# A change to a kernel

A Trainium2 kernel in Tile for eight cores. Each change is traced through the code before it is run; then its result is given, and at the end why.

## The inputs

From the reference program:

~~~python
D_MODEL = 1024
BATCH = 1
SEQ = 1024
DEPTH = 1
DEC_BATCH = 1
DEC_SEQ = 256
PAST_LEN = 128
D_CONV = D_MODEL
CONV_WIDTH = 3
D_MLSTM = D_MODEL
N_MLSTM_HEADS = 4
HEAD_DIM = D_MLSTM // N_MLSTM_HEADS
CHUNK = 128
N_GATE_SLOTS = 4
D_IN = 4 * D_CONV + 5 * D_MLSTM + N_GATE_SLOTS * N_MLSTM_HEADS + 2 * D_MODEL
EPS = 1e-6
NEG_BIG = -1e30
kernel_name = "hybrid_conv_mlstm_bidir_encoder"
_drawn_inputs = setup_float32
def setup_float32(seed: int = 0) -> dict:
    key = jax.random.key(0)
    ks = jax.random.split(key, 20)
    f32 = jnp.float32
    D = D_MODEL
    nrm = lambda k, shape, s: jax.random.normal(k, shape, f32) * s
    forget_base = 3.0 + jnp.linspace(0.0, 3.0, N_MLSTM_HEADS, dtype=f32)
    b_gates = jnp.stack([
        nrm(ks[0], (DEPTH, N_MLSTM_HEADS), 0.1),
        forget_base + nrm(ks[1], (DEPTH, N_MLSTM_HEADS), 0.1),
        nrm(ks[2], (DEPTH, N_MLSTM_HEADS), 0.1),
        forget_base + nrm(ks[3], (DEPTH, N_MLSTM_HEADS), 0.1),
    ], axis=1)
    return {
        "x_prompt": nrm(ks[4], (BATCH, SEQ, D), 1.0),
        "x_sample": nrm(ks[5], (DEC_BATCH, DEC_SEQ, D), 1.0),
        "c_prompt": nrm(ks[6], (BATCH, D), 1.0),
        "c_sample": nrm(ks[7], (DEC_BATCH, D), 1.0),
        "w_ada": nrm(ks[8], (DEPTH, D, 3 * D), 0.1 * D ** -0.5),
        "b_ada": nrm(ks[9], (DEPTH, 3 * D), 0.02),
        "norm_g": 1.0 + nrm(ks[10], (DEPTH, D), 0.02),
        "w_in": nrm(ks[11], (DEPTH, D, D_IN), D ** -0.5),
        "b_gates": b_gates,
        "conv_w": nrm(ks[12], (DEPTH, CONV_WIDTH, D_CONV), CONV_WIDTH ** -0.5),
        "conv_b": nrm(ks[13], (DEPTH, D_CONV), 0.02),
        "mh_norm_g": 1.0 + nrm(ks[14], (DEPTH, D_MLSTM), 0.02),
        "w_proj_conv": nrm(ks[15], (DEPTH, D_CONV, D), D_CONV ** -0.5),
        "w_proj_mlstm": nrm(ks[16], (DEPTH, D_MLSTM, D), D_MLSTM ** -0.5),
        "w_out": nrm(ks[17], (DEPTH, D, D), D ** -0.5),
        "final_norm_g": 1.0 + nrm(ks[18], (D,), 0.02),
    }
def setup_float32(seed=0):
    import zlib
    import numpy as np
    out = dict(_drawn_inputs(seed))
    spreads = {}
    factors = {'b_ada': 6.929,
     'norm_g': 8.0,
     'b_gates': 4.101,
     'conv_b': 172.109,
     'mh_norm_g': 200.0,
     'w_proj_mlstm': 3.117,
     'final_norm_g': 22.149}
    for name, (base, spread) in spreads.items():
        noise = np.random.default_rng([zlib.crc32(name.encode()), seed]).standard_normal(out[name].shape)
        drawn = base * np.exp(spread * noise) if base else spread * noise
        out[name] = jnp.asarray(drawn.astype(out[name].dtype))
    for name, factor in factors.items():
        out[name] = (out[name] * factor).astype(out[name].dtype)
    return out
def setup_inputs():
    return {k: jnp.asarray(v).astype(jnp.bfloat16) for k, v in setup_float32(0).items()}
~~~

## The kernel

This version passes the check below. Parts that the changes do not touch are left out, as marked.

~~~python
import numpy as np
import concourse.bass as bass
import concourse.tile as tile
from concourse import mybir
from concourse.replica_groups import get_cc_xor_peer_info
BF = mybir.dt.bfloat16
F16 = mybir.dt.float16
F32 = mybir.dt.float32
ALU = mybir.AluOpType
ACT = mybir.ActivationFunctionType
AX = mybir.AxisListType
EPS = 1e-6
NEG = -1.0e30
NCH = 14
G8 = [list(range(8))]
ALLAX = ("core_a", "core_b", "hbm")
def input_shard_spec():
    return {
        "w_ada": (None, None, ALLAX),
        "b_ada": (None, ALLAX),
    }
def _tables():
# ... lines 23 to 32 left out
    for p in range(8):
# ... lines 34 to 36 left out
        core[p, :, 3] = 16.0 * (1 - p // 4)
    return const, ident.astype(np.float16), sel, core
def kernel(tc, ins, outs):
    nc = tc.nc
# ... lines 41 to 45 left out
    V, S, PE, GP, SP = nc.vector, nc.scalar, nc.tensor, nc.gpsimd, nc.sync
    x_p, x_s = ins["x_prompt"], ins["x_sample"]
    w_in = ins["w_in"]
    COL = dict(cb=0, cc=1024, cx=2048, cz=3072, q=4096, k=5120, v=6144, o=7168, mz=8192)
    GPRE, GMERGE = 9216, 9232
# ... lines 51 to 54 left out
    ):
        def pmm(shape, dt=F32, name="mm"):
            return ps.tile(shape, dt, tag="mm", bufs=6, name=name)
        def ptr(shape, dt=F32, name="tr"):
            return ps.tile(shape, dt, tag="tr", bufs=2, name=name)
        ET = mybir.EngineType
        order = tc.manual_schedule(engines={ET.PE, ET.DVE, ET.Activation, ET.SP, ET.Pool})
        order.__enter__()
        wada = sb.tile([128, 8, 384], BF, name="wada", tag="wadagm")
        cT = sb.tile([128, 2, 8], BF, name="cT")
        S.dma_start(out=cT[:, 0, :], in_=ins["c_prompt"][0, :].rearrange("(p j) -> p j", j=8))
        S.dma_start(out=cT[:, 1, :], in_=ins["c_sample"][0, :].rearrange("(p j) -> p j", j=8))
        S.preload_act_table_set("natural_log_exp_and_others")
        badar = sb.tile([1, 384], BF, name="badar")
        SP.dma_start(out=badar[:], in_=ins["b_ada"][:, :])
        ng8 = sb.tile([8, 128], BF, name="ng8")
        SP.dma_start(out=ng8[:], in_=ins["norm_g"][0, :].rearrange("(i p) -> i p", p=128))
        SP.dma_start(out=wada[:], in_=ins["w_ada"][0].rearrange("(p j) c -> p j c", j=8))
        identh = sb.tile([128, 128], F16, name="identh")
        SP.dma_start(out=identh[:], in_=identh_d[:, :])
        def pvec(name, src, n, dt=BF):
            t_ = sb.tile([128, n], dt, name=name)
            GP.dma_start(out=t_[:], in_=src)
            return t_
        wg16 = sb.tile([128, 8, 16], BF, name="wg16")
        GP.dma_start(out=wg16[:], in_=w_in[0, :, GPRE:GPRE + 16].rearrange("(k p) c -> p k c", p=128))
        bg = sb.tile([128, 16], BF, name="bg")
        GP.dma_start(out=bg[:], in_=ins["b_gates"].rearrange("o a b -> o (a b)").to_broadcast([128, 16]))
        pid = nc.partition_id()
        hh = pid % 4
        rr = pid // 4
        wvg = sb.tile([128, 8, 260], BF, name="wvg", tag="wch", bufs=NCH)
        xt = []
        for tb in range(5):
            if tb == 4:
                S.dma_start(out=wvg[:, :, 0:256], in_=w_in[0, :, bass.ds(hh * 256 + COL["v"], 256)].rearrange("(k p) c -> p k c", p=128))
            t_ = sb.tile([128, 1024], BF, name=f"x{tb}", tag=f"x{tb}")
            src = x_p[0, bass.ds(rr * 512 + tb * 128, 128), :] if tb < 4 else x_s[0, bass.ds(rr * 128, 128), :]
            S.dma_start(out=t_[:], in_=src)
            xt.append(t_)
        ss = sb.tile([128, 6], F32, name="ss")
        V.memset(ss[:], 1024.0)
        epsc = sb.tile([128, 1], F32, name="epsc")
        V.memset(epsc[:], EPS)
        vt = sb.tile([128, 5, 257], BF, name="vt")
        V.memset(vt[:, :, 256:257], 1.0)
        onesf = sb.tile([128, 128], F32, name="onesf")
        V.memset(onesf[:], 1.0)
        onesr = sb.tile([2, 1], F32, name="onesr")
        V.memset(onesr[:], 1.0)
        onesb = sb.tile([128, 1], BF, name="onesb")
        V.memset(onesb[:], 1.0)
        onesr2 = sb.tile([1, 2], BF, name="onesr2")
        V.memset(onesr2[:], 1.0)
        identb = sb.tile([128, 128], BF, name="identb")
        V.tensor_copy(out=identb[:], in_=identh[:])
        ngb = sb.tile([128, 8], F32, name="ngb")
        hv = V.partition_id() % 4
        pmod = ptr([128, 3, 2], name="pmod")
        png = ptr([128, 8], name="png")
        PE.matmul(png[:], lhsT=ng8[:], rhs=identb[0:8, 0:8], start=True, stop=True)
        V.tensor_copy(out=ngb[:], in_=png[:])
        for i in range(3):
            for j in range(8):
                PE.matmul(pmod[:, i, :], lhsT=wada[:, j, i * 128:(i + 1) * 128], rhs=cT[:, :, j], start=(j == 0), stop=False)
            PE.matmul(pmod[:, i, :], lhsT=badar[:, i * 128:(i + 1) * 128], rhs=onesr2[:], start=False, stop=True)
        mymod = sb.tile([128, 6], F32, name="mymod")
        modi = V.tensor_copy(out=mymod[:].rearrange("p (i c) -> p i c", c=2), in_=pmod[:])
        allmod = sb.tile([128, 8, 6], F32, name="allmod")
# ... lines 124 to 126 left out
        def gated(eng, out, in_):
            i_ = eng.dma_start(out=out, in_=in_)
            tc.add_manual_dep(i_.ins, modi.ins.name, mybir.DependencyInfo(mybir.DependencyClass.Sync, mybir.DependencyReason.DATA), reason="after the modulation send")
            return i_
        def wchunk(name):
            return sb.tile([128, 8, 260], BF, name=name, tag="wch", bufs=NCH)
        def wload(name, src, gate_=False):
            t_ = wchunk(name)
            (gated if gate_ else SP.dma_start)(*((SP,) if gate_ else ()), out=t_[:, :, 0:256], in_=src.rearrange("(k p) c -> p k c", p=128))
            return t_
        def wcols(name, off):
            return wload(name, w_in[0, :, bass.ds(hh * 256 + off, 256)], True)
        wkk = wcols("wk", COL["k"])
        xh = sb.tile([2, 1024], BF, name="xh", tag="xhs")
        gated(SP, xh[0:1, :], x_p[0, bass.ds(512 - rr, 1), :])
        gated(SP, xh[1:2, :], x_s[0, bass.ds(128 - rr, 1), :])
        const = sb.tile([128, 640], F32, name="const")
        gated(SP, const[:], const_d[:, :])
        identf = const[:, 0:128]
        ident2 = identf[0:2, 0:2]
        wq = wcols("wq", COL["q"])
        sel = sb.tile([2, 256], F32, name="sel")
        gated(SP, sel[:], sel_d[:, :])
        u01 = sb.tile([128, 4], F32, name="u01")
        gated(SP, u01[:], core_d[bass.ds(pid, 1), :, :].rearrange("o p c -> (o p) c"))
        wmz = wcols("wmz", COL["mz"])
        wo = wcols("wo", COL["o"])
        wcc = wcols("wcc", COL["cc"])
        wcx = wcols("wcx", COL["cx"])
        wcb = wcols("wcb", COL["cb"])
        wcz = wcols("wcz", COL["cz"])
        cw = sb.tile([128, 2, 3], BF, name="cw")
        for i in range(3):
            gated(GP, cw[:, :, i], ins["conv_w"][0, i, bass.ds(hh * 256, 256)].rearrange("(b p) -> p b", p=128))
        cbias = sb.tile([128, 2], BF, name="cbias")
        gated(GP, cbias[:], ins["conv_b"][0, bass.ds(hh * 256, 256)].rearrange("(b p) -> p b", p=128))
        mhg = sb.tile([128, 2], BF, name="mhg")
        gated(GP, mhg[:], ins["mh_norm_g"][0, bass.ds(hh * 256, 256)].rearrange("(b p) -> p b", p=128))
        fgc = sb.tile([128, 8], BF, name="fgc")
        gated(GP, fgc[:], ins["final_norm_g"].rearrange("(i p) -> p i", p=128))
        wm = [wload(f"wm{i}", w_in[0, :, GMERGE + 256 * i:GMERGE + 256 * (i + 1)]) for i in range(8)]
        wpm = [wload(f"wpm{i}", ins["w_proj_mlstm"][0, :, 256 * i:256 * (i + 1)]) for i in range(4)]
        wpc = [wload(f"wpc{i}", ins["w_proj_conv"][0, :, 256 * i:256 * (i + 1)]) for i in range(4)]
        wou = [wload(f"wou{i}", ins["w_out"][0, :, 256 * i:256 * (i + 1)]) for i in range(4)]
        mhalf = sb.tile([128, 5], F32, name="mhalf")
        GP.memset(mhalf[:], -0.5)
        rstd = sb.tile([128, 6], F32, name="rstd")
        sqj = sb.tile([128, 1024], BF, name="sqj", tag="sqj")
        sqv = sb.tile([128, 1024], BF, name="sqv", tag="u")
        xn = [None] * 6
        hT = sb.tile([128, 8, 642], F16, name="hT")
        warm = pmm([128, 384], name="warm")
        ptp = [pmm([128, 2, 512], F16, name="ptp") for _ in range(4)]
        pts = [ptr([128, 4, 128], F16, name="pts") for _ in range(2)]
        def sumsq(tb, on_v):
            np_ = 128 if tb < 5 else 2
            xx = xt[tb] if tb < 5 else xh
            if on_v:
                return V.scalar_tensor_tensor(out=sqv[0:np_, :], in0=xx[:], scalar=1.0, in1=xx[:], op0=ALU.mult, op1=ALU.mult, accum_out=ss[0:np_, tb:tb + 1])
            return S.activation(out=sqj[0:np_, :], in_=xx[:], func=ACT.Square, accum_out=ss[0:np_, tb:tb + 1])
        def rstds(g0, g1):
            S.activation(out=rstd[:, g0:g1], in_=ss[:, g0:g1], func=ACT.Ln, scale=1.0 / 1024, bias=epsc[:, 0:1])
            S.activation(out=rstd[:, g0:g1], in_=rstd[:, g0:g1], func=ACT.Exp, scale=-0.5)
        def normed(tb, dst, on_v=True):
            np_ = 128 if tb < 5 else 2
            xx = xt[tb] if tb < 5 else xh
            xn[tb] = xx[:].bitcast(F16)
            if on_v:
                V.tensor_scalar(out=xn[tb], in0=xx[:], scalar1=rstd[0:np_, tb:tb + 1], scalar2=None, op0=ALU.mult)
            else:
                S.activation(out=xn[tb], in_=xx[:], func=ACT.Copy, scale=rstd[0:np_, tb:tb + 1])
            if dst is not None:
                turned(tb, dst)
        def turned(tb, dst):
            np_ = 128 if tb < 5 else 2
            for k in range(8):
                PE.transpose(dst(tb, k), xn[tb][:, k * 128:(k + 1) * 128], identh[0:np_, 0:np_])
        def warmup(n):
            for _ in range(n):
                PE.matmul(warm[:], lhsT=identb[:], rhs=wada[:, 0, :], start=True, stop=True)
        dstp = lambda tb_, k: ptp[k // 2][:, k % 2, tb_ * 128:(tb_ + 1) * 128]
        warmup(8)
        sumsq(0, False)
        sumsq(1, False)
        sumsq(2, True)
        rstds(0, 2)
        sumsq(3, False)
        normed(0, dstp)
        normed(1, dstp)
        rstds(2, 4)
        sumsq(4, False)
        rstds(4, 5)
        V.tensor_copy(out=wvg[:, :, 256:260], in_=wg16[:].rearrange("p k (s h) -> p k s h", h=4)[:, :, :, bass.ds(hv, 1)].rearrange("p k s o -> p k (s o)"))
        bg4 = sb.tile([128, 4], F32, name="bg4")
        V.tensor_copy(out=bg4[:], in_=bg[:].rearrange("p (s h) -> p s h", h=4)[:, :, bass.ds(hv, 1)].rearrange("p s o -> p (s o)"))
        modv = allmod[:].rearrange("p r (i c) -> p (r i) c", c=2)
        gs = sb.tile([128, 2, 8], F32, name="gs")
        for c in range(2):
            V.scalar_tensor_tensor(out=gs[:, c, :], in0=modv[:, 8:16, c], scalar=1.0, in1=ngb[:], op0=ALU.add, op1=ALU.mult)
        shp = modv[:, 0:8, :]
        def evict(c, k, a, b, src, on_v):
            if on_v:
                V.tensor_scalar(out=hT[:, k, a:b], in0=src, scalar1=gs[:, c, k:k + 1], scalar2=shp[:, k, c:c + 1], op0=ALU.mult, op1=ALU.add)
            else:
                S.activation(out=hT[:, k, a:b], in_=src, func=ACT.Identity, scale=gs[:, c, k:k + 1], bias=shp[:, k, c:c + 1])
        normed(2, dstp)
        normed(3, dstp)
        KORD = (0, 6, 1, 7, 2, 5, 3, 4)
        for k in KORD:
            evict(0, k, 0, 512, ptp[k // 2][:, k % 2, :], k < 5)
            if k == 1:
                normed(4, None)
        pvs = [pmm([128, 260], name="pv") for _ in range(2)]
        for k in KORD:
            for tb in range(2):
                PE.matmul(pvs[tb][:], lhsT=hT[:, k, tb * 128:(tb + 1) * 128], rhs=wvg[:, k, :], start=(k == KORD[0]), stop=(k == KORD[-1]))
            if k == 7:
                turned(4, lambda tb_, k_: pts[k_ // 4][:, k_ % 4, :])
        xoT = sb.tile([128, 8, 160], F16, name="xoT")
        for k2 in range(4):
            V.tensor_copy(out=xoT[:, 2 * k2:2 * k2 + 2, 0:128], in_=ptp[k2][:, :, bass.ds(hv * 128, 128)])
        for k in range(8):
            evict(1, k, 512, 640, pts[k // 4][:, k % 4, :], k < 4)
        for k4 in range(2):
            V.tensor_copy(out=xoT[:, 4 * k4:4 * k4 + 4, 128:160], in_=pts[k4][:, :, bass.ds(hv * 32, 32)])
        gate = sb.tile([128, 2, 8], F32, name="gate")
        V.tensor_copy(out=gate[:].rearrange("p c k -> p k c"), in_=modv[:, 16:24, :])
        hown = sb.tile([128, 8, 160], F16, name="hown")
        gph = GP.partition_id() % 4
        rown = sb.tile([128, 2], F32, name="rown")
        GP.tensor_copy(out=rown[:, 0:1], in_=rstd[:, bass.ds(gph, 1)])
        GP.tensor_copy(out=rown[:, 1:2], in_=rstd[:, 4:5])
        rhl = sb.tile([128, 2, 2], BF, name="rhl")
        GP.tensor_copy(out=rhl[:, 0, :], in_=rown[:])
        GP.tensor_tensor(out=rhl[:, 1, :], in0=rown[:], in1=rhl[:, 0, :], op=ALU.subtract)
        GP.tensor_copy(out=hown[:, :, 0:128], in_=hT[:, :, bass.ds(gph * 128, 128)])
        GP.tensor_copy(out=hown[:, :, 128:160], in_=hT[:, :, bass.ds(gph * 32 + 512, 32)])
        ghalf = sb.tile([128, 2, 8], F32, name="ghalf")
        V.tensor_scalar(out=ghalf[:], in0=gate[:], scalar1=0.5, scalar2=None, op0=ALU.mult)
        order.__exit__(None, None, None)
        order = tc.manual_schedule(engines={ET.PE})
        order.__enter__()
        cwf = sb.tile([128, 2, 3], F32, name="cwf")
        GP.tensor_scalar(out=cwf[:], in0=cw[:], scalar1=0.5, scalar2=None, op0=ALU.mult)
        cbf = sb.tile([128, 2], F32, name="cbf")
        GP.tensor_scalar(out=cbf[:], in0=cbias[:], scalar1=0.5, scalar2=None, op0=ALU.mult)
        mhf = sb.tile([128, 2], F32, name="mhf")
        GP.tensor_scalar(out=mhf[:], in0=mhg[:], scalar1=0.25, scalar2=None, op0=ALU.mult)
        fgf = sb.tile([128, 8], F32, name="fgf")
        GP.tensor_copy(out=fgf[:], in_=fgc[:])
        gt = sb.tile([128, 5, 4], F32, name="gt")
        for tb in range(5):
            if tb > 1:
                pv = pmm([128, 260], name="pv")
                for k in range(8):
                    PE.matmul(pv[:], lhsT=hT[:, k, tb * 128:(tb + 1) * 128], rhs=wvg[:, k, :], start=(k == 0), stop=(k == 7))
            else:
                pv = pvs[tb]
            S.activation(out=vt[:, tb, 0:256], in_=pv[:, 0:256], func=ACT.Copy)
            V.tensor_tensor(out=gt[:, tb, :], in0=pv[:, 256:260], in1=bg4[:], op=ALU.add)
        lf2 = sb.tile([128, 5, 2], F32, name="lf2")
        i2 = sb.tile([128, 5, 2], F32, name="i2")
        g4 = gt[:].rearrange("p t (d s) -> p t d s", s=2)
        V.tensor_copy(out=i2[:], in_=g4[:, :, :, 0])
        nab = wk.tile([128, 5, 2], F32, name="nab")
        fpre = wk.tile([128, 5, 2], F32, name="fpre")
        V.tensor_copy(out=fpre[:], in_=g4[:, :, :, 1])
        V.scalar_tensor_tensor(out=nab[:], in0=fpre[:], scalar=-1.0, in1=fpre[:], op0=ALU.mult, op1=ALU.min)
        S.activation(out=nab[:], in_=nab[:], func=ACT.Exp)
        S.activation(out=nab[:], in_=nab[:], func=ACT.Ln, bias=1.0)
        V.scalar_tensor_tensor(out=lf2[:], in0=fpre[:], scalar=0.0, in1=nab[:], op0=ALU.min, op1=ALU.subtract)
        def proj_T(w_, blk, a, b, p_):
            for k in range(8):
                PE.matmul(p_[:, 0:b - a], lhsT=w_[:, k, blk * 128:(blk + 1) * 128], rhs=hT[:, k, a:b], start=(k == 0), stop=(k == 7))
        CH = ((0, 320), (320, 640))
        zm = sb.tile([128, 2, 640], BF, name="zm", tag="x4")
        NST = 2 * 2 * 257 + 2
        NTS, T0S = (48, 64, 48), (0, 48, 112)
        mystate = sb.tile([128, NST], F16, name="mystate")
        pst_t = sb.tile([128, NST], F16, name="pst_t")
        yc = sb.tile([128, 4, 2, 160], BF, name="yc")
        ym = sb.tile([128, 4, 2, 160], BF, name="ym")
        yck = sb.tile([128, 4, 2, 160], BF, name="yck")
        ymk = sb.tile([128, 4, 2, 160], BF, name="ymk")
        oalls = [[sb.tile([n_, 4, 1024], BF, name=f"oall{i}_{q}") for q in range(2)] for i, n_ in enumerate((128, 64))]
        ccm = tc.collective(replica_groups=G8, shared_outs=[t_[:] for t_ in (pst_t, yck, ymk, *oalls[0], *oalls[1])], sems=9)
        cc = ccm.__enter__()
        def peer_of(core, x, node):
            return get_cc_xor_peer_info(core, x, node_id_4=node)
        def exchange(sem, sends, dst):
            for arm in tc.SwitchCoreId(engines=[ET.Pool], n=128):
                rank = arm.logical % 8
                total = 0
                for x, o_, i_ in sends:
                    peer = peer_of(arm.logical, x, arm.node_id_4)
                    o_ = o_(rank) if callable(o_) else o_
                    i_ = i_(rank ^ x) if callable(i_) else i_
                    cc.remote_dma(o_, i_, remote_sem=cc.sems[sem], pid=peer.peer_pid, routing_id=peer.peer_routing_id, dma_engine_mask=peer.peer_dma_mask)
                    total += peer_of(arm.logical ^ x, x, arm.node_id_4).peer_dma_mask.bit_count()
                cc.wait_inc(cc.sems[sem], total, acquire=[dst[:]])
        def gates_block(blk, mid=None):
            for a, b in CH:
                pz = pmm([128, 320], name="pz")
                proj_T(wmz, blk, a, b, pz)
                if mid is not None and a == 0:
                    mid()
                tz = wk.tile([128, 320], F32, name="tz", tag="tz")
                S.activation(out=tz[:], in_=pz[:], func=ACT.Tanh, scale=0.5)
                V.scalar_tensor_tensor(out=tz[:], in0=tz[:], scalar=1.0, in1=pz[:], op0=ALU.add, op1=ALU.mult)
                po = pmm([128, 320], name="po")
                proj_T(wo, blk, a, b, po)
                to = wk.tile([128, 320], F32, name="to", tag="yb")
                S.activation(out=to[:], in_=po[:], func=ACT.Tanh, scale=0.5)
                V.scalar_tensor_tensor(out=zm[:, blk, a:b], in0=to[:], scalar=1.0, in1=tz[:], op0=ALU.add, op1=ALU.mult)
        def conv_u(blk, mid=None):
            u = sb.tile([128, 644], BF, name=f"u{blk}", tag="u")
            for a, b in ((0, 321), (321, 642)):
                pc = pmm([128, 321], name="pc")
                proj_T(wcc, blk, a, b, pc)
                ccs = wk.tile([128, 321], F32, name="ccs")
                S.activation(out=ccs[:], in_=pc[:], func=ACT.Copy)
                if mid is not None:
                    mid(0 if a == 0 else 2)
                px = pmm([128, 321], name="px")
                proj_T(wcx, blk, a, b, px)
                if mid is not None:
# ... lines 353 to 355 left out
                else:
                    V.tensor_tensor(out=u[:, 322:513], in0=ccs[:, 0:191], in1=px[:, 0:191], op=ALU.mult)
                    V.tensor_tensor(out=u[:, 515:643], in0=ccs[:, 191:319], in1=px[:, 191:319], op=ALU.mult)
                    hv2 = wk.tile([128, 2], F32, name="hv2")
                    V.tensor_tensor(out=hv2[:], in0=ccs[:, 319:321], in1=px[:, 319:321], op=ALU.mult)
                    GP.tensor_scalar(out=u[:, 0:514:513], in0=u01[:, 0:2], scalar1=hv2[:, 0:1], scalar2=None, op0=ALU.mult)
                    GP.tensor_scalar(out=u[:, 514:644:129], in0=u01[:, 0:2], scalar1=hv2[:, 1:2], scalar2=None, op0=ALU.mult)
            y = sb.tile([128, 642], BF, name=f"yconv{blk}")
            V.tensor_scalar(out=y[:], in0=u[:, 0:642], scalar1=cwf[:, blk, 0:1], scalar2=cbf[:, blk:blk + 1], op0=ALU.mult, op1=ALU.add)
            for i in (1, 2):
                t_ = wk.tile([128, 642], BF, name="yt")
                V.tensor_scalar(out=t_[:], in0=u[:, i:i + 642], scalar1=cwf[:, blk, i:i + 1], scalar2=None, op0=ALU.mult)
                V.tensor_tensor(out=y[:], in0=y[:], in1=t_[:], op=ALU.add)
            return y
        def conv_y(blk, y, mid=None):
            for n_, (a, b, ya) in enumerate(((0, 512, 0), (512, 640, 514))):
                if mid is not None and n_:
                    mid(0)
                n = b - a
                pb = pmm([128, 512], name="pb")
                proj_T(wcb, blk, a, b, pb)
                yb = wk.tile([128, 512], F32, name="yb", tag="yb")
                V.tensor_tensor(out=yb[:, 0:n], in0=y[:, ya:ya + n], in1=pb[:, 0:n], op=ALU.mult)
                pz = pmm([128, 512], name="pcz")
                proj_T(wcz, blk, a, b, pz)
                tz = wk.tile([128, 512], F32, name="tcz", tag="tz")
                S.activation(out=tz[:, 0:n], in_=pz[:, 0:n], func=ACT.Tanh, scale=0.5)
                V.scalar_tensor_tensor(out=tz[:, 0:n], in0=tz[:, 0:n], scalar=1.0, in1=pz[:, 0:n], op0=ALU.add, op1=ALU.mult)
                dst = yc[:, :, blk, 0:128] if a == 0 else yc[:, :, blk, 128:160]
                V.tensor_tensor(out=dst, in0=yb[:, 0:n].rearrange("p (h t) -> p h t", h=4), in1=tz[:, 0:n].rearrange("p (h t) -> p h t", h=4), op=ALU.mult)
        kT = sb.tile([128, 2, 640], F16, name="kT")
        qT = sb.tile([128, 2, 640], F16, name="qT")
        ib = sb.tile([128, 5, 2], F32, name="ib")
        bcol = sb.tile([128, 5, 2], F32, name="bcol")
        mcol = sb.tile([128, 5, 2], F32, name="mcol")
        bL = sb.tile([128, 2, 2], F32, name="bL")
        Gd = [sb.tile([2, 640], F32, name=f"Gd{d}") for d in range(2)]
        Gbc = [sb.tile([128, 640], F32, name=f"Gbc{d}", tag=f"x{2+d}") for d in range(2)]
        g_d = nc.dram_tensor("g_rows", [2, 640], F32, kind="Internal")
        E_ = sb.tile([2, 2, 2], F32, name="E_")
        SEQ = ((0, 512), (512, 640))
        def halo():
            pth = ptr([128, 8, 2], F16, name="pth")
            i_ = sumsq(5, False)
            tc.add_manual_dep(i_.ins, lastq.ins.name, mybir.DependencyInfo(mybir.DependencyClass.Sync, mybir.DependencyReason.DATA), reason="behind the q projection")
            rstds(5, 6)
            normed(5, lambda tb_, k: pth[:, k, :])
            for c in range(2):
                hal = wk.tile([128, 8], F32, name="hal")
                V.tensor_tensor(out=hal[:], in0=pth[:, :, c], in1=gs[:, c, :], op=ALU.mult)
                V.tensor_tensor(out=hT[:, :, 640 + c], in0=hal[:], in1=shp[:, :, c], op=ALU.add)
        def cums():
            lfd = lf2[:].rearrange("p t d -> p d t")
            pb = ptr([128, 2, 5], name="pb")
            for d in range(2):
                PE.matmul(pb[:, d, :], lhsT=const[:, 384 + 128 * d:512 + 128 * d], rhs=lfd[:, d, :], start=True, stop=True)
            pT = ptr([128, 2, 5], name="pT")
            PE.matmul(pT[:], lhsT=onesf[:], rhs=lfd, start=True, stop=True)
            cum = sb.tile([128, 2, 5], F32, name="cum")
            for d in range(2):
                o_, r_ = cum[:, d, 0:4], pT[:, d, 0:4]
                if d:
                    o_, r_ = o_[:, ::-1], r_[:, ::-1]
                V.tensor_tensor_scan(out=o_, data0=onesf[:, 0:4], data1=r_, initial=0.0, op0=ALU.mult, op1=ALU.add)
            V.tensor_copy(out=cum[:, :, 4], in_=pT[:, :, 4])
            exc = sb.tile([128, 2, 5], F32, name="exc")
            V.tensor_tensor(out=exc[:], in0=cum[:], in1=pT[:], op=ALU.subtract)
            bv = bcol[:].rearrange("p t d -> p d t")
            V.tensor_tensor(out=bv, in0=exc[:], in1=pb[:], op=ALU.add)
            V.tensor_tensor(out=ib[:], in0=i2[:], in1=bcol[:], op=ALU.subtract)
            for d in range(2):
                V.tensor_copy(out=bL[:, 0, d:d + 1], in_=cum[:, d, 3 * (1 - d):3 * (1 - d) + 1])
            V.tensor_copy(out=bL[:, 1, :], in_=cum[:, :, 4])
        def rows():
            for si, (a, b) in enumerate(SEQ):
                pr = ptr([2, b - a], name=f"prow{si}")
                for tb in ((0, 1, 2, 3), (4,))[si]:
                    PE.transpose(pr[:, tb % 4 * 128:tb % 4 * 128 + 128], ib[:, tb, :], identf)
                for d in range(2):
                    o_, r_ = Gd[d][:, a:b], pr[:]
                    if d:
                        o_, r_ = o_[:, ::-1], r_[:, ::-1]
                    V.tensor_tensor_scan(out=o_, data0=onesr[:].to_broadcast([2, b - a]), data1=r_, initial=NEG, op0=ALU.mult, op1=ALU.max)
            for d in range(2):
                e_ = Gd[0][:, 511:640:128] if d == 0 else Gd[1][:, 0:513:512]
                V.tensor_scalar(out=E_[:, :, d], in0=e_, scalar1=sel[:, 128 * d:128 * d + 1], scalar2=None, op0=ALU.mult)
            for d in range(2):
                GP.dma_start(out=g_d[d:d + 1, :], in_=Gd[d][d:d + 1, :])
            for d in range(2):
                GP.dma_start(out=Gbc[d][:], in_=g_d[d:d + 1, :].to_broadcast([128, 640]))
        mEb = sb.tile([128, 2], BF, name="mEb")
        wst = sb.tile([128, 5], F32, name="wst")
        def endm():
            pE = ptr([128, 2, 2], name="pE")
            PE.matmul(pE[:], lhsT=onesf[0:2, :], rhs=E_[:].rearrange("p s d -> p (s d)"), start=True, stop=True)
            mE = sb.tile([128, 2, 2], F32, name="mE")
            V.tensor_tensor(out=mE[:], in0=pE[:], in1=bL[:], op=ALU.add)
            V.tensor_tensor(out=mE[:], in0=mE[:], in1=bL[:], op=ALU.max)
            mEs = sb.tile([128, 2], F32, name="mEs")
            V.tensor_scalar(out=mEs[:], in0=mE[:, :, 0], scalar1=u01[:, 1:2], scalar2=None, op0=ALU.mult)
            V.scalar_tensor_tensor(out=mEs[:], in0=mE[:, :, 1], scalar=u01[:, 0:1], in1=mEs[:], op0=ALU.mult, op1=ALU.add)
            V.tensor_copy(out=mEb[:], in_=mEs[:])
            bLs = sb.tile([128, 2], F32, name="bLs")
            V.tensor_scalar(out=bLs[:], in0=bL[:, :, 0], scalar1=u01[:, 1:2], scalar2=None, op0=ALU.mult)
            V.scalar_tensor_tensor(out=bLs[:], in0=bL[:, :, 1], scalar=u01[:, 0:1], in1=bLs[:], op0=ALU.mult, op1=ALU.add)
            V.tensor_tensor(out=bLs[:], in0=bLs[:], in1=mEb[:], op=ALU.subtract)
            ibs = sb.tile([128, 5], F32, name="ibs")
            V.tensor_scalar(out=ibs[:], in0=ib[:, :, 0], scalar1=u01[:, 1:2], scalar2=None, op0=ALU.mult)
            V.scalar_tensor_tensor(out=ibs[:], in0=ib[:, :, 1], scalar=u01[:, 0:1], in1=ibs[:], op0=ALU.mult, op1=ALU.add)
            S.activation(out=wst[:, 0:4], in_=ibs[:, 0:4], func=ACT.Exp, bias=bLs[:, 0:1])
            S.activation(out=wst[:, 4:5], in_=ibs[:, 4:5], func=ACT.Exp, bias=bLs[:, 1:2])
        def gcols():
            pgc = ptr([128, 5, 2, 2], name="pgc")
            for tb in range(5):
                for d in range(2):
                    PE.transpose(pgc[:, tb, d, :], Gd[d][:, tb * 128:(tb + 1) * 128], ident2)
            for d in range(2):
                V.tensor_tensor(out=mcol[:, :, d], in0=pgc[:, :, d, d], in1=bcol[:, :, d], op=ALU.add)
        def proj_k(blk, n_):
            a, b = CH[n_]
            p_ = pmm([128, 320], name="pk")
            proj_T(wkk, blk, a, b, p_)
            S.activation(out=kT[:, blk, a:b], in_=p_[:], func=ACT.Copy, scale=1.0 / 16)
        def proj_q(blk, n_):
            a, b = CH[n_]
            p_ = pmm([128, 320], name="pq")
            proj_T(wq, blk, a, b, p_)
            return S.activation(out=qT[:, blk, a:b], in_=p_[:], func=ACT.Copy)
        rB = sb.tile([128, 160], F32, name="rB")
        rsq = sb.tile([128, 160], BF, name="rsq")
        def rown_rows():
            prB = ptr([128, 2, 128], name="prB")
            for c in range(2):
                for q in range(2):
                    PE.matmul(prB[:, c, :], lhsT=rhl[:, q, c:c + 1].to_broadcast([128, 128]), rhs=identb[:], start=(q == 0), stop=(q == 1))
            V.tensor_copy(out=rB[:, 0:128], in_=prB[:, 0, :])
            V.tensor_copy(out=rB[:, 128:160], in_=prB[:, 1, bass.ds(hv * 32, 32)])
            S.activation(out=rsq[:], in_=rB[:], func=ACT.Square, scale=float(np.sqrt(8 * EPS)))
        proj_k(0, 0)
        proj_k(0, 1)
# ... lines 496 to 504 left out
        kt = sb.tile([128, 5, 256], F16, name="kt", tag="x0")
        vw = sb.tile([128, 5, 257], F16, name="vw", tag="x1")
        for tbs in ((0, 1, 2, 3), (4,)):
            pk_ = pmm([128, len(tbs), 2, 128], F16, name="pkt")
            for tb in tbs:
                for blk in range(2):
                    PE.transpose(pk_[:, tb % 4, blk, :], kT[:, blk, tb * 128:(tb + 1) * 128], identh[:])
            for t0_ in tbs[::2]:
                t1_ = min(t0_ + 2, tbs[-1] + 1)
                V.tensor_copy(out=kt[:, t0_:t1_, :], in_=pk_[:, t0_ - tbs[0]:t1_ - tbs[0]].rearrange("p t b c -> p t (b c)"))
        gates_block(0, endm)
        for tb in range(5):
            V.tensor_scalar(out=vw[:, tb, :], in0=vt[:, tb, :], scalar1=wst[:, tb:tb + 1], scalar2=None, op0=ALU.mult)
        for si, tbs in enumerate(((0, 1, 2, 3), (4,))):
            for blk in range(2):
                pst = pmm([128, 257], name="pst")
                for n_, tb in enumerate(tbs):
                    PE.matmul(pst[:], lhsT=kt[:, tb, blk * 128:(blk + 1) * 128], rhs=vw[:, tb, :], start=(n_ == 0), stop=(n_ == len(tbs) - 1))
                o_ = (si * 2 + blk) * 257
                lastst = S.activation(out=mystate[:, o_:o_ + 257], in_=pst[:], func=ACT.Copy, scale=1.0 / 16)
        V.tensor_copy(out=mystate[:, NST - 2:NST].bitcast(BF), in_=mEb[:])
        exchange(0, [(4, pst_t[:], mystate[:])], pst_t)
        gcols()
        halo()
        def after_state(i_):
            tc.add_manual_dep(i_.ins, lastst.ins.name, mybir.DependencyInfo(mybir.DependencyClass.Sync, mybir.DependencyReason.DATA), reason="behind the state exchange")
        Wd = {}
        for sj in range(5):
            pS = pmm([128, 512], name="pS")
            a, b = (0, 512) if sj < 4 else (512, 640)
            for blk in range(2):
                PE.matmul(pS[:, 0:b - a], lhsT=kT[:, blk, sj * 128:(sj + 1) * 128], rhs=qT[:, blk, a:b], start=(blk == 0), stop=(blk == 1))
            for d in range(2):
                if sj == 4:
# ... lines 539 to 543 left out
                D = sb.tile([128, hi - lo], BF, name=f"D{sj}_{d}")
                dg = wk.tile([128, 128], F32, name="dg", bufs=3)
                dlo = sj * 128
                after_state(V.tensor_tensor(out=dg[:], in0=Gbc[d][:, dlo:dlo + 128], in1=const[:, 128 * (1 + d):128 * (2 + d)], op=ALU.add))
                S.activation(out=D[:, dlo - lo:dlo - lo + 128], in_=dg[:], func=ACT.Exp, scale=-1.0, bias=ib[:, sj, d:d + 1])
                if d == 0 and hi > dlo + 128:
                    after_state(S.activation(out=D[:, 128:hi - lo], in_=Gbc[d][:, dlo + 128:hi], func=ACT.Exp, scale=-1.0, bias=ib[:, sj, d:d + 1]))
                if d == 1 and dlo > lo:
                    after_state(S.activation(out=D[:, 0:dlo - lo], in_=Gbc[d][:, lo:dlo], func=ACT.Exp, scale=-1.0, bias=ib[:, sj, d:d + 1]))
                W_ = D
                lastw = V.tensor_tensor(out=W_[:], in0=pS[:, lo - a:hi - a], in1=D[:], op=ALU.mult)
                Wd[sj, d] = (W_, lo)
        gates_block(1)
        mrec = sb.tile([128, 2], F32, name="mrec")
        i_ = V.tensor_copy(out=mrec[:], in_=pst_t[:, NST - 2:NST].bitcast(BF))
        tc.add_manual_dep(i_.ins, lastw.ins.name, mybir.DependencyInfo(mybir.DependencyClass.Sync, mybir.DependencyReason.DATA), reason="behind the scores")
        mt = sb.tile([128, 2, 5], F32, name="mt")
        fac = sb.tile([128, 2, 5], F32, name="fac")
        pfac = sb.tile([128, 2, 5], F32, name="pfac")
        emm = sb.tile([128, 2, 5], F32, name="emm")
        for d in range(2):
            mp = sb.tile([128, 2], F32, name=f"mp{d}")
            V.tensor_scalar(out=mp[:], in0=mrec[:], scalar1=u01[:, d:d + 1], scalar2=None, op0=ALU.mult)
            bp = sb.tile([128, 5], F32, name=f"bp{d}")
            V.tensor_scalar(out=bp[:, 0:4], in0=bcol[:, 0:4, d], scalar1=mp[:, 0:1], scalar2=None, op0=ALU.add)
            V.tensor_scalar(out=bp[:, 4:5], in0=bcol[:, 4:5, d], scalar1=mp[:, 1:2], scalar2=None, op0=ALU.add)
            V.tensor_tensor(out=mt[:, d, :], in0=mcol[:, :, d], in1=bp[:], op=ALU.max)
            V.tensor_tensor(out=fac[:, d, :], in0=mcol[:, :, d], in1=mt[:, d, :], op=ALU.subtract)
            V.tensor_tensor(out=pfac[:, d, :], in0=bp[:], in1=mt[:, d, :], op=ALU.subtract)
        S.activation(out=fac[:], in_=fac[:], func=ACT.Exp)
        S.activation(out=pfac[:], in_=pfac[:], func=ACT.Exp)
        S.activation(out=emm[:], in_=mt[:], func=ACT.Exp, scale=-1.0)
# ... lines 576 to 578 left out
        def fbp(tb, c0, c1, oF, oB, oP):
            for d, o_ in ((0, oF), (1, oB)):
                js = [4] if tb == 4 else [j for j in range(4) if (j <= tb if d == 0 else j >= tb)]
                for n_, j in enumerate(js):
                    W_, lo = Wd[j, d]
                    PE.matmul(o_, lhsT=W_[:, tb * 128 - lo:(tb + 1) * 128 - lo], rhs=vt[:, j, c0:c1], start=(n_ == 0), stop=(n_ == len(js) - 1))
            for blk in range(2):
                b_ = ((0 if tb < 4 else 1) * 2 + blk) * 257
                PE.matmul(oP, lhsT=qT[:, blk, tb * 128:(tb + 1) * 128], rhs=pst_t[:, b_ + c0:b_ + c1], start=(blk == 0), stop=(blk == 1))
        dsb = sb.tile([128, 3, 5], F32, name="dsb")
        dn = sb.tile([128, 2, 5], F32, name="dn")
        rd = sb.tile([128, 2, 5], F32, name="rd")
        cf = sb.tile([128, 3, 5], F32, name="cf")
# ... lines 592 to 607 left out
        hss = sb.tile([128, 5], F32, name="hss")
        hms = []
        for tb in range(5):
# ... lines 611 to 613 left out
            hm = sb.tile([128, 256], F32, name=f"hm{tb}")
# ... lines 615 to 617 left out
            hj = wk.tile([128, 256], F32, name="hj")
            S.activation(out=hj[:], in_=hm[:], func=ACT.Square, accum_out=hss[:, tb:tb + 1])
            hms.append(hm)
        hrs = sb.tile([128, 5], F32, name="hrs")
        GP.tensor_scalar(out=hss[:], in0=hss[:], scalar1=1.0 / 256, scalar2=EPS, op0=ALU.mult, op1=ALU.add)
        GP.tensor_tensor(out=hrs[:], in0=hss[:], in1=mhalf[:], op=ALU.pow)
        hbs = []
        for tb in range(5):
            hb = sb.tile([128, 256], BF, name=f"hb{tb}")
            S.activation(out=hb[:], in_=hms[tb][:], func=ACT.Copy, scale=hrs[:, tb:tb + 1])
            hbs.append(hb)
        def ym_part(tb):
            pt = ptr([128, 2, 128], BF, name="pht")
            for blk in range(2):
                PE.transpose(pt[:, blk, :], hbs[tb][:, blk * 128:(blk + 1) * 128], identb[:])
            for blk in range(2):
                if tb < 4:
                    V.scalar_tensor_tensor(out=ym[:, tb, blk, 0:128], in0=pt[:, blk, :], scalar=mhf[:, blk:blk + 1], in1=zm[:, blk, tb * 128:(tb + 1) * 128], op0=ALU.mult, op1=ALU.mult)
                else:
                    V.scalar_tensor_tensor(out=ym[:, :, blk, 128:160], in0=pt[:, blk, :].rearrange("p (h t) -> p h t", h=4), scalar=mhf[:, blk:blk + 1], in1=zm[:, blk, 512:640].rearrange("p (h t) -> p h t", h=4), op0=ALU.mult, op1=ALU.mult)
        def a2a(sem, y_, yk):
            exchange(sem, [(d_, (lambda k: yk[:, k % 4]), (lambda k: y_[:, k % 4])) for d_ in (1, 2, 3, 0)], yk)
# ... lines 640 to 647 left out
        gm = sb.tile([128, 16, 160], BF, name="gm", tag="wadagm")
# ... lines 649 to 658 left out
        mgs = [sb.tile([128, 8, NTS[pc]], BF, name=f"mg{pc}") for pc in range(3)]
        def merge(pc, m0):
            n = NTS[pc]
            ts = slice(T0S[pc], T0S[pc] + n)
            acc = wk.tile([128, 4, n], F32, name="acc", tag="tz")
            acc2 = wk.tile([128, 4, n], F32, name="acc2", tag="yb")
            for y_, w_, g0, dst in ((ymk, wpm, 8, acc), (yck, wpc, 0, acc2)):
                pp = pmm([128, 4, n], name="pp")
                for m in range(4):
                    for k in range(8):
                        PE.matmul(pp[:, m, :], lhsT=w_[(m0 + m) // 2][:, k, (m0 + m) % 2 * 128:(m0 + m) % 2 * 128 + 128], rhs=y_[:, k // 2, k % 2, ts], start=(k == 0), stop=(k == 7))
                V.scalar_tensor_tensor(out=dst[:], in0=gm[:, g0 + m0:g0 + m0 + 4, ts], scalar=1.0, in1=pp[:], op0=ALU.add, op1=ALU.mult)
            V.tensor_tensor(out=mgs[pc][:, m0:m0 + 4, :], in0=acc[:], in1=acc2[:], op=ALU.add)
        stats = {}
        ptO, pss = {}, {}
        gB = sb.tile([128, 8, 48], F32, name="gB")
        fgB = sb.tile([128, 8, 48], BF, name="fgB")
        ex = lambda t_, n: t_.rearrange("p (k o) -> p k o", o=1).to_broadcast([128, 8, n])
        GP.tensor_copy(out=gB[:, :, 0:16], in_=ex(ghalf[:, 0, :], 16))
        GP.tensor_copy(out=gB[:, :, 16:48], in_=ex(ghalf[:, 1, :], 32))
        GP.tensor_copy(out=fgB[:], in_=ex(fgc[:], 48))
        def wproj(po, pc, m):
            for k in range(8):
                PE.matmul(po, lhsT=wou[m // 2][:, k, (m % 2) * 128:(m % 2) * 128 + 128], rhs=mgs[pc][:, k, :], start=(k == 0), stop=(k == 7))
        def project(pc, m0, nm):
# ... lines 684 to 690 left out
            res = wk.tile([128, nm, n], F32, name="res", tag="tz")
            V.tensor_tensor(out=res[:], in0=po[:], in1=g_, op=ALU.mult)
            V.tensor_tensor(out=res[:], in0=res[:], in1=xoT[:, ms, t0:t0 + n], op=ALU.add)
            sq = wk.tile([128, nm, n], BF, name="sq", bufs=3)
            S.activation(out=sq[:], in_=res[:], func=ACT.Square)
            rfg = wk.tile([128, nm, n], BF, name="rfg", bufs=3)
# ... lines 697 to 699 left out
        def project_t(pc, ms):
            n = NTS[pc]
            if ms[0] == 0:
                ptO[pc] = [pmm([n, 1024 >> pc // 2], BF, name="ptO") for _ in range(1 + pc // 2)]
                pss[pc] = ptr([n, 1], name="pss")
            for m in ms:
                if m == 0:
                    PE.matmul(pss[pc][:], lhsT=rsq[:, T0S[pc]:T0S[pc] + n], rhs=onesb[:], start=True, stop=False)
                PE.matmul(pss[pc][:], lhsT=stats[pc, m][0], rhs=onesb[:], start=False, stop=(m == 7))
            for m in ms:
                o_ = m * 128 if pc < 2 else m % 4 * 128
                PE.transpose(ptO[pc][m // 4 if pc == 2 else 0][:, o_:o_ + 128], stats[pc, m][1], identb[:])
        def place(pc):
            p0 = 64 * (pc // 2)
            return oalls[pc % 2], p0, slice(p0, p0 + NTS[pc])
        def finish(pc):
            n = NTS[pc]
            frr = sb.tile([n, 1], F32, name=f"frr{pc}")
# ... lines 718 to 768 left out
~~~

## The check

Each version is built for the chip and then run in the instruction-level simulator with its race detector on. The run must end, and the outputs must be finite and agree with the reference within bounds. A version can fail by a data race, a semaphore race, a deadlock, NaN or inf, wrong values, a read of memory that it has not written, or a refusal by the build. The simulator fills memory that was never written with NaN and refuses most reads of bytes that still belong to an earlier tile. Tile gives a tile its slot at its first write; tiles of one tag take their slots in the order in which the code first writes them, while other ready work may be reordered; a deadlock over slots is found when the kernel is built. The race detector takes semaphore waits and drains, with what follows from them, as order. Queue order serves between TensorE's matmuls and transposes, except in the row-tile case below; on another engine it does not order a compute instruction's write after an earlier compute instruction's read, whatever the distance. It also counts as data races, when nothing orders them, two engines on one PSUM bank and 32-partition quadrant, reads included; two matmuls from different row tiles of one tiling mode into one bank and quadrant; and two Pool instructions in which different Q7 cores both read or both write the same 16 partitions, the cores being counted from each operand's start partition. A wait on an engine's compute instruction covers its earlier compute instructions. Most reads of SBUF or PSUM bytes last written under another tensor's name are refused, padding included.

## Change 1, to the kernel above

~~~diff
--- before.py
+++ after.py
@@ -65,21 +65,15 @@
         S.dma_start(out=cT[:, 0, :], in_=ins["c_prompt"][0, :].rearrange("(p j) -> p j", j=8))
         S.dma_start(out=cT[:, 1, :], in_=ins["c_sample"][0, :].rearrange("(p j) -> p j", j=8))
         S.preload_act_table_set("natural_log_exp_and_others")
+        SP.dma_start(out=wada[:], in_=ins["w_ada"][0].rearrange("(p j) c -> p j c", j=8))
+        ng8 = sb.tile([8, 128], BF, name="ng8")
+        SP.dma_start(out=ng8[:], in_=ins["norm_g"][0, :].rearrange("(i p) -> i p", p=128))
         badar = sb.tile([1, 384], BF, name="badar")
         SP.dma_start(out=badar[:], in_=ins["b_ada"][:, :])
-        ng8 = sb.tile([8, 128], BF, name="ng8")
-        SP.dma_start(out=ng8[:], in_=ins["norm_g"][0, :].rearrange("(i p) -> i p", p=128))
-        SP.dma_start(out=wada[:], in_=ins["w_ada"][0].rearrange("(p j) c -> p j c", j=8))
         identh = sb.tile([128, 128], F16, name="identh")
         SP.dma_start(out=identh[:], in_=identh_d[:, :])
-        def pvec(name, src, n, dt=BF):
-            t_ = sb.tile([128, n], dt, name=name)
-            GP.dma_start(out=t_[:], in_=src)
-            return t_
         wg16 = sb.tile([128, 8, 16], BF, name="wg16")
-        GP.dma_start(out=wg16[:], in_=w_in[0, :, GPRE:GPRE + 16].rearrange("(k p) c -> p k c", p=128))
         bg = sb.tile([128, 16], BF, name="bg")
-        GP.dma_start(out=bg[:], in_=ins["b_gates"].rearrange("o a b -> o (a b)").to_broadcast([128, 16]))
         pid = nc.partition_id()
         hh = pid % 4
         rr = pid // 4
@@ -87,13 +81,16 @@
         xt = []
         for tb in range(5):
             if tb == 4:
-                S.dma_start(out=wvg[:, :, 0:256], in_=w_in[0, :, bass.ds(hh * 256 + COL["v"], 256)].rearrange("(k p) c -> p k c", p=128))
+                SP.dma_start(out=wg16[:], in_=w_in[0, :, GPRE:GPRE + 16].rearrange("(k p) c -> p k c", p=128))
+                for k0 in (0, 4):
+                    S.dma_start(out=wvg[:, k0:k0 + 4, 0:256], in_=w_in[0, k0 * 128:k0 * 128 + 512, bass.ds(hh * 256 + COL["v"], 256)].rearrange("(k p) c -> p k c", p=128))
+                SP.dma_start(out=bg[:], in_=ins["b_gates"].rearrange("o a b -> o (a b)").to_broadcast([128, 16]))
             t_ = sb.tile([128, 1024], BF, name=f"x{tb}", tag=f"x{tb}")
             src = x_p[0, bass.ds(rr * 512 + tb * 128, 128), :] if tb < 4 else x_s[0, bass.ds(rr * 128, 128), :]
             S.dma_start(out=t_[:], in_=src)
             xt.append(t_)
         ss = sb.tile([128, 6], F32, name="ss")
-        V.memset(ss[:], 1024.0)
+        V.memset(ss[:], 1.0)
         epsc = sb.tile([128, 1], F32, name="epsc")
         V.memset(epsc[:], EPS)
         vt = sb.tile([128, 5, 257], BF, name="vt")
@@ -182,10 +179,10 @@
             np_ = 128 if tb < 5 else 2
             xx = xt[tb] if tb < 5 else xh
             if on_v:
-                return V.scalar_tensor_tensor(out=sqv[0:np_, :], in0=xx[:], scalar=1.0, in1=xx[:], op0=ALU.mult, op1=ALU.mult, accum_out=ss[0:np_, tb:tb + 1])
-            return S.activation(out=sqj[0:np_, :], in_=xx[:], func=ACT.Square, accum_out=ss[0:np_, tb:tb + 1])
+                return V.scalar_tensor_tensor(out=sqv[0:np_, :], in0=xx[:], scalar=1.0 / 1024, in1=xx[:], op0=ALU.mult, op1=ALU.mult, accum_out=ss[0:np_, tb:tb + 1])
+            return S.activation(out=sqj[0:np_, :], in_=xx[:], func=ACT.Square, scale=1.0 / 32, accum_out=ss[0:np_, tb:tb + 1])
         def rstds(g0, g1):
-            S.activation(out=rstd[:, g0:g1], in_=ss[:, g0:g1], func=ACT.Ln, scale=1.0 / 1024, bias=epsc[:, 0:1])
+            S.activation(out=rstd[:, g0:g1], in_=ss[:, g0:g1], func=ACT.Ln, bias=epsc[:, 0:1])
             S.activation(out=rstd[:, g0:g1], in_=rstd[:, g0:g1], func=ACT.Exp, scale=-0.5)
         def normed(tb, dst, on_v=True):
             np_ = 128 if tb < 5 else 2
@@ -204,21 +201,21 @@
         def warmup(n):
             for _ in range(n):
                 PE.matmul(warm[:], lhsT=identb[:], rhs=wada[:, 0, :], start=True, stop=True)
-        dstp = lambda tb_, k: ptp[k // 2][:, k % 2, tb_ * 128:(tb_ + 1) * 128]
+        tcol = lambda k: ptp[k % 2 * 2 + k // 4][:, k // 2 % 2]
+        dstp = lambda tb_, k: tcol(k)[:, tb_ * 128:(tb_ + 1) * 128]
         warmup(8)
         sumsq(0, False)
-        sumsq(1, False)
-        sumsq(2, True)
-        rstds(0, 2)
-        sumsq(3, False)
+        sumsq(1, True)
+        rstds(0, 1)
+        sumsq(2, False)
         normed(0, dstp)
+        sumsq(3, True)
+        rstds(1, 3)
         normed(1, dstp)
-        rstds(2, 4)
-        sumsq(4, False)
-        rstds(4, 5)
+        rstds(3, 4)
+        normed(2, dstp)
+        normed(3, dstp)
         V.tensor_copy(out=wvg[:, :, 256:260], in_=wg16[:].rearrange("p k (s h) -> p k s h", h=4)[:, :, :, bass.ds(hv, 1)].rearrange("p k s o -> p k (s o)"))
-        bg4 = sb.tile([128, 4], F32, name="bg4")
-        V.tensor_copy(out=bg4[:], in_=bg[:].rearrange("p (s h) -> p s h", h=4)[:, :, bass.ds(hv, 1)].rearrange("p s o -> p (s o)"))
         modv = allmod[:].rearrange("p r (i c) -> p (r i) c", c=2)
         gs = sb.tile([128, 2, 8], F32, name="gs")
         for c in range(2):
@@ -229,24 +226,33 @@
                 V.tensor_scalar(out=hT[:, k, a:b], in0=src, scalar1=gs[:, c, k:k + 1], scalar2=shp[:, k, c:c + 1], op0=ALU.mult, op1=ALU.add)
             else:
                 S.activation(out=hT[:, k, a:b], in_=src, func=ACT.Identity, scale=gs[:, c, k:k + 1], bias=shp[:, k, c:c + 1])
-        normed(2, dstp)
-        normed(3, dstp)
-        KORD = (0, 6, 1, 7, 2, 5, 3, 4)
-        for k in KORD:
-            evict(0, k, 0, 512, ptp[k // 2][:, k % 2, :], k < 5)
-            if k == 1:
-                normed(4, None)
         pvs = [pmm([128, 260], name="pv") for _ in range(2)]
-        for k in KORD:
+        for k in range(8):
+            evict(0, k, 0, 256, tcol(k)[:, 0:256], k % 2 == 0)
             for tb in range(2):
-                PE.matmul(pvs[tb][:], lhsT=hT[:, k, tb * 128:(tb + 1) * 128], rhs=wvg[:, k, :], start=(k == KORD[0]), stop=(k == KORD[-1]))
-            if k == 7:
-                turned(4, lambda tb_, k_: pts[k_ // 4][:, k_ % 4, :])
+                PE.matmul(pvs[tb][:], lhsT=hT[:, k, tb * 128:(tb + 1) * 128], rhs=wvg[:, k, :], start=(k == 0), stop=(k == 7))
+        for k in range(8):
+            evict(0, k, 256, 512, tcol(k)[:, 256:512], k % 2 == 0)
         xoT = sb.tile([128, 8, 160], F16, name="xoT")
-        for k2 in range(4):
-            V.tensor_copy(out=xoT[:, 2 * k2:2 * k2 + 2, 0:128], in_=ptp[k2][:, :, bass.ds(hv * 128, 128)])
+        def own_copy(b_):
+            k0 = b_ // 2 + 4 * (b_ % 2)
+            V.tensor_copy(out=xoT[:, k0:k0 + 3:2, 0:128], in_=ptp[b_][:, :, bass.ds(hv * 128, 128)])
+        own_copy(0)
+        own_copy(1)
+        sumsq(4, True)
+        rstds(4, 5)
+        normed(4, None)
+        pv2 = pmm([128, 260], name="pv")
+        for k in range(8):
+            PE.matmul(pv2[:], lhsT=hT[:, k, 256:384], rhs=wvg[:, k, :], start=(k == 0), stop=(k == 7))
+        pvs.append(pv2)
+        turned(4, lambda tb_, k_: pts[k_ // 4][:, k_ % 4, :])
         for k in range(8):
             evict(1, k, 512, 640, pts[k // 4][:, k % 4, :], k < 4)
+        bg4 = sb.tile([128, 4], F32, name="bg4")
+        V.tensor_copy(out=bg4[:], in_=bg[:].rearrange("p (s h) -> p s h", h=4)[:, :, bass.ds(hv, 1)].rearrange("p s o -> p (s o)"))
+        own_copy(2)
+        own_copy(3)
         for k4 in range(2):
             V.tensor_copy(out=xoT[:, 4 * k4:4 * k4 + 4, 128:160], in_=pts[k4][:, :, bass.ds(hv * 32, 32)])
         gate = sb.tile([128, 2, 8], F32, name="gate")
@@ -276,7 +282,7 @@
         GP.tensor_copy(out=fgf[:], in_=fgc[:])
         gt = sb.tile([128, 5, 4], F32, name="gt")
         for tb in range(5):
-            if tb > 1:
+            if tb > 2:
                 pv = pmm([128, 260], name="pv")
                 for k in range(8):
                     PE.matmul(pv[:], lhsT=hT[:, k, tb * 128:(tb + 1) * 128], rhs=wvg[:, k, :], start=(k == 0), stop=(k == 7))
~~~

### Trace

1. Hunks in the diff's order.
 - SP loads reordered to `wada`, `ng8`, `badar`, `identh`; `pvec` removed; the GP loads of `wg16` and `bg` removed.
 - In the `tb == 4` trip, `wg16` and `bg` load on SP, and `wvg[:, k0:k0 + 4, 0:256]` loads on S in two halves.
 - `ss` memset becomes 1.0; `sumsq` applies 1/1024 itself; `rstds` loses its scale.
 - `tcol` remaps the eight transposes onto the four `ptp` banks; sums and normalisations are regrouped; `bg4` moves down.
 - Evictions split into columns 0:256 and 256:512, interleaved with the `pvs` matmuls; `own_copy` replaces the `k2` loop; `pv2` is new in tag "mm"; tile 4 moves late.
 - The gate loop uses `pvs` for tb 0 to 2.

2. Loads. Does every moved tile have a writer before its read? `wada`, `ng8`, `badar` and `identh` are written on SP before `png`, `pmod` and the transposes read them. `wg16` is [128, 8, 16] from `w_in[0, :, 9216:9232]`: BF to BF, so no cast, which HWDGE could not do. It names 128*8 = 1024 runs, or 64 per engine at 16 engines, far below the 65,535 that the Trainium skill gives for an SP queue. `bg` repeats its source over 128 partitions; a source may repeat, and each destination element is named once. Both precede the gated loads on SP, so neither stands behind `modi`. No printed line calls `pvec`; calls in left-out lines cannot be seen.

3. `wvg` halves. Trip k0=0 takes rows 0:512 into slots 0..3; k0=4 takes rows 512:1024 into 4..7. All eight are covered. Columns 256:260 come from the V copy of `wg16`, placed before the first matmul that reads `wvg[:, k, :]`. `wvg` remains the first tile written in tag "wch", ahead of `wkk`, so the order of the 14 slots is unaltered.

4. Scale arithmetic. On S, Square of x/32 sums to sum(x^2)/1024. On V, (x * 1/1024) * x sums to the same. `rstds` then takes Ln(ss + EPS), as Ln(ss/1024 + EPS) did. Rows 2..127 of column 5 hold 1.0, formerly 1024/1024, so `rstds(5, 6)` in `halo` still reads finite written values. The S scale is an immediate and the accumulator outputs stay F32.

5. Are all `rstd` columns made in time? The calls are (0,1), (1,3), (3,4), (4,5), then (5,6). S order: sumsq 0, rstds(0,1), sumsq 2, rstds(1,3), rstds(3,4). V order: sumsq 1, normed 0, sumsq 3, normed 1, normed 2, normed 3. rstds(1,3) needs V's sumsq 1, which waits only on x1. rstds(3,4) needs sumsq 3, which stands before normed 1 on V. normed 1 needs rstds(1,3), and S reaches that without waiting for normed 1. No cycle forms. Each `normed` writes its x tile in place after that tile's sum, because it reads the resulting `rstd`.

6. `tcol` map. k=0: ptp0 half 0; k=2: ptp0 half 1; k=4 and 6: ptp1; k=1 and 3: ptp2; k=5 and 7: ptp3. Eight distinct halves, each 512 F16 = 1 KiB, two to a 2 KiB bank. Each transpose writes 128 contiguous 2-byte elements at a 256-byte multiple, so the paired-word writes stay inside the slice.

7. `own_copy`. b_=0: k0=0, k 0 and 2. b_=1: k0=4, k 4 and 6. b_=2: k0=1, k 1 and 3. b_=3: k0=5, slice 5:8:2, k 5 and 7. This inverts `tcol` exactly, and `xoT[:, :, 0:128]` is complete after the fourth call.

8. Bank conflicts: can an evict of columns 0:256 run while PE still transposes columns 256:512 of the same bank? The code writes all four tiles' transposes before any evict, and Tile's bank tracking serialises two engines on one bank within a tensor, so the evict waits for normed 3's transposes. Even k is on V (ptp0, ptp1) and odd k on S (ptp2, ptp3), so the two evictors hold separate banks. `own_copy(2)` and `(3)` on V follow S's evicts of those tiles under the same tracking.

9. Tag "mm", six slots, in first-write order: warm, ptp0, ptp2, ptp1, ptp3, `pvs[0]`. `pvs[1]` is seventh and takes warm's slot, whose only users are the eight warmup matmuls already ahead on PE. `pv2` is eighth and needs a ptp. ptp0's last readers are the k 0 and 2 evicts and `own_copy(0)`. Does V reach `own_copy(0)` without `pv2`? Its earlier entries need allmod and transposes, never `pv2`. ptp0 is freed; ptp1 follows by `own_copy(1)`.

10. Next, `pv` for tb=3 is ninth. If it needed ptp2, it would wait for `own_copy(2)`, after V's `evict(1, ...)`, which needs `turned(4)`. `turned(4)` is written before the tb=3 matmuls and needs nothing from them, so this also closes. `turned(4)` needs normed 4 on V, after rstds(4,5) on S, after sumsq 4 on V; S's evicts ahead of that Ln wait on transposes and `gs` only. Tag "tr": png and pmod are evacuated by `ngb` and `mymod` before `pts` takes their slots.

11. Accumulation groups. `pvs[0]` and `pvs[1]` interleave by k in separate banks, start at k=0 and stop at k=7, so neither `start` clears the other's bits. Trip k=0 reads `hT[:, 0, 0:256]` from V's evict, k=1 from S's, and k=7 is S's last. `pv2` reads `hT[:, k, 256:384]`, written by the second evict loop over all eight k. It is appended as `pvs[2]`, and `if tb > 2` sends tb 3 and 4 to fresh tiles. All five blocks are formed once.

12. Remaining reads. `bg4` is written before the gate loop adds it. `hT` columns 512:640 and `rstd[:, 4:5]` are written before the GP copies into `hown` and `rown`. `sqv` in tag "u" is last written by sumsq 4, before any `conv_u`. `zm` in tag "x4" comes after tile 4's transposes. SBUF tile shapes are unchanged, so space is too.

13. Weighing. No printed line gives a cycle, a missing writer or a wrong index. The riskiest new access is `pv2` taking a bank that V and S were draining; `own_copy(0)`, placed ahead of it and dependent on nothing behind it, closes that. Residual risk lies in left-out lines. The forecast is a pass.

Verdict before the run: it passes the check (chance of passing: 88 in 100).

### Result

The version passed the check.

## Why change 1 passed

A near version deadlocked:

~~~text
concourse.bass_interp.DeadlockException: Deadlock detected!
Tile pv_380 (needed by I-381, InstMatmult from kernel.py::237) is waiting for a slot of tag 'mm' of pool 'ps' (bufs=6); all of that tag's slots are held by ptp_281, ptp_282, ptp_283, ptp_284, pv_343, pv_344.
Tile wm5_244 (needed by I-245, InstDMACopy from kernel.py::132) is waiting for a slot of tag 'wch' of pool 'sb' (bufs=14); all of that tag's slots are held by wcb_220, wcc_216, wcx_218, wcz_222, wk_199, wm0_234, wm1_236, wm2_238, wm3_240, wm4_242, wmz_212, wo_214, wq_206, wvg_126.
If the tiles on a line above must be live at the same time, raise bufs= for their tag or give some of them another tag.
[cut]
~~~

From that version to this one (the hunks that bear on the fault; 2 others are left out):

~~~diff
--- before.py
+++ after.py
@@ -230,4 +234,10 @@
         for k in range(8):
             evict(0, k, 256, 512, tcol(k)[:, 256:512], k % 2 == 0)
+        xoT = sb.tile([128, 8, 160], F16, name="xoT")
+        def own_copy(b_):
+            k0 = b_ // 2 + 4 * (b_ % 2)
+            V.tensor_copy(out=xoT[:, k0:k0 + 3:2, 0:128], in_=ptp[b_][:, :, bass.ds(hv * 128, 128)])
+        own_copy(0)
+        own_copy(1)
         sumsq(4, True)
         rstds(4, 5)
@@ -242,8 +252,6 @@
         bg4 = sb.tile([128, 4], F32, name="bg4")
         V.tensor_copy(out=bg4[:], in_=bg[:].rearrange("p (s h) -> p s h", h=4)[:, :, bass.ds(hv, 1)].rearrange("p s o -> p (s o)"))
-        xoT = sb.tile([128, 8, 160], F16, name="xoT")
-        for b_ in range(4):
-            k0 = b_ // 2 + 4 * (b_ % 2)
-            V.tensor_copy(out=xoT[:, k0:k0 + 3:2, 0:128], in_=ptp[b_][:, :, bass.ds(hv * 128, 128)])
+        own_copy(2)
+        own_copy(3)
         for k4 in range(2):
             V.tensor_copy(out=xoT[:, 4 * k4:4 * k4 + 4, 128:160], in_=pts[k4][:, :, bass.ds(hv * 32, 32)])
~~~

The place that could most easily break is `pv2`. Tag "mm" has `bufs=6`. First writes on PE run `warm`, `ptp[0]`, `ptp[2]`, `ptp[1]`, `ptp[3]`, `pvs[0]`, `pvs[1]`, `pv2`. `pvs[1]` can take the slot of `warm`, so `pv2`, the eighth, must have a `ptp` bank, and a `ptp` tile is released only after its last reader, its own-column copy into `xoT`.

In the near version all four copies stood in `for b_ in range(4):`, after `bg4` and so behind `evict(1, ...)` on V. Those evictions read `pts`, written by `turned(4, ...)`, which PE issues after the `pv2` matmuls. Under `tc.manual_schedule` PE and V keep that order, so PE waits for V and V for PE.

The message matches: `pv_380` waits for "mm", whose six slots are held by `ptp_281` to `ptp_284`, `pv_343` and `pv_344`. The line on `wm5_244` is likely a consequence: `wvg_126`, the first of the 14 "wch" holders, still has matmuls queued behind the stall.

Here `own_copy(0)` and `own_copy(1)` precede `sumsq(4, True)`. They read only what the transposes wrote, and nothing ahead of them on V waits for the `pv2` matmuls, so `ptp[0]` and `ptp[1]` come free before V waits for tile 4. The rule is slot assignment at first write, from the check's text and the message.

On a chip. No chip run of this version is shown, and a pass in the simulator leaves that open.

The trace in hindsight. The forecast was right. Step 9 decided it: it counted `pv2` as eighth and named `own_copy(0)` as the release that waits for nothing behind it; step 10 closed the later wait through `turned(4)`.

Step 5 is false in "which waits only on x1": in V's manual order `sumsq(1, True)` also stands behind `modi`, hence behind the `pmod` matmuls and `wada`. None of these waits for S's sums, so no cycle forms and the conclusion holds.

Step 10 is too narrow in "wait on transposes and `gs` only": S's evictions also read `shp`, a view of `allmod`, as their bias. That tile already feeds `gs`, and it does not depend on tile 4, so the conclusion stands. Step 13 is false in "a bank that V and S were draining": `pv2` can take only `ptp[0]` or `ptp[1]`, and V alone reads those, as step 8 says of the evictions.

Step 2 on `pvec` and step 9 on the only users of `warm` rested partly on left-out lines. The build settles the first doubt; on the second, the near message lists no `warm` tile among the six holders, so its slot had been given up by then.

To carry over. When a new tile is added to a full PSUM tag under a manual schedule, count the first writes, find the last reader of the tile whose slot it must take, and check that this reader is not queued behind work that needs instructions issued after the new tile's own.
